# A change to a kernel

A Trainium2 kernel in Tile. Each change is traced through the code before it is run; then its result is given, and at the end why.

## The inputs

From the reference program:

~~~python
D_MODEL = 1024
BATCH = 1
SEQ = 512
DEPTH = 2
DEC_BATCH = 8
DEC_SEQ = 8
PAST_LEN = 4096
PAGE_SIZE = 128
N_EVEN = (DEPTH + 1) // 2
N_ODD = DEPTH // 2
MIX_HALF = D_MODEL // 2
A_WIDTH = MIX_HALF
CONV_W = 3
B_KDIM = 128
B_VDIM = 128
B_HEADS = MIX_HALF // B_VDIM
C_KDIM = 128
C_VDIM = 128
C_HEADS = MIX_HALF // C_VDIM
D_HDIM = 64
D_HEADS = MIX_HALF // D_HDIM
D_WIDTH = D_HEADS * D_HDIM
D_W_RANK = 64
D_A_RANK = 64
D_G_RANK = 128
D_FF = ((8 * D_MODEL // 3 + 127) // 128) * 128
N_MEM = 256
X_HEADS = 4
X_HDIM = D_MODEL // X_HEADS
CHUNK = 64
NORM_EPS = 1e-6
RWKV_GN_EPS = 64e-5
ROPE_BASE = 10000.0
EVEN_SIZES = (A_WIDTH, A_WIDTH, A_WIDTH, B_HEADS * B_KDIM, B_HEADS * B_KDIM, B_HEADS * B_VDIM, B_HEADS * B_VDIM)
C_SIZES = (C_HEADS * C_KDIM, C_HEADS * C_KDIM, C_HEADS * C_VDIM, C_HEADS * C_VDIM)
D_SIZES = (D_WIDTH, D_WIDTH, D_WIDTH, D_W_RANK, D_A_RANK, D_G_RANK)
EVEN_IN = sum(EVEN_SIZES)
C_IN = sum(C_SIZES)
D_IN = sum(D_SIZES)
ODD_IN = C_IN + D_IN
~~~

The reference program's inputs, by name, type and shape:

~~~text
x_prompt: float32 [1, 512, 1024]
x_sample: float32 [8, 8, 1024]
state_conv: float32 [1, 8, 2, 512]
state_hgrn: float32 [1, 8, 4, 128, 128]
state_ret: float32 [1, 8, 4, 128, 128]
state_rwkv: float32 [1, 8, 8, 64, 64]
state_shift: float32 [1, 8, 1792]
cache_mem_k: float32 [2, 8, 256, 4, 256]
cache_mem_v: float32 [2, 8, 256, 4, 256]
mem_prompt: float32 [1, 256, 1024]
ffn1_norm: float32 [2, 1024]
ffn1_w_gu: float32 [2, 1024, 5632]
ffn1_w_down: float32 [2, 2816, 1024]
mix_norm: float32 [2, 1024]
even_w_in: float32 [1, 1024, 3584]
even_w_out: float32 [1, 1024, 1024]
conv_w: float32 [1, 3, 512]
hgrn_lb: float32 [2, 512]
hgrn_gnorm: float32 [1, 512]
odd_w_in: float32 [1, 1024, 3840]
odd_w_out: float32 [1, 1024, 1024]
ret_gnorm: float32 [1, 512]
rwkv_mu: float32 [1, 1792]
rwkv_w0: float32 [1, 512]
rwkv_w2: float32 [1, 64, 512]
rwkv_a0: float32 [1, 512]
rwkv_a2: float32 [1, 64, 512]
rwkv_g2: float32 [1, 128, 512]
rwkv_k_k: float32 [1, 512]
rwkv_k_a: float32 [1, 512]
rwkv_r_k: float32 [1, 8, 64]
rwkv_lnx_g: float32 [1, 512]
rwkv_lnx_b: float32 [1, 512]
xattn_norm: float32 [2, 1024]
mem_norm: float32 [2, 1024]
xattn_wq: float32 [2, 1024, 1024]
xattn_wkv: float32 [2, 1024, 2048]
xattn_wo: float32 [2, 1024, 1024]
ffn2_norm: float32 [2, 1024]
ffn2_w_gu: float32 [2, 1024, 5632]
ffn2_w_down: float32 [2, 2816, 1024]
final_norm: float32 [1024]
~~~

## The kernel

This version passes the check below. Parts that the changes do not touch are left out, as marked.

~~~python
import math
from contextlib import ExitStack
import ml_dtypes
import numpy as np
import concourse.bass as bass
import concourse.tile as tile
from concourse import mybir
F32 = mybir.dt.float32
F32R = mybir.dt.float32r
U8 = mybir.dt.uint8
BF16 = mybir.dt.bfloat16
AF = mybir.ActivationFunctionType
# ... lines 13 to 20 left out
T = TP + NB * TS
# ... lines 22 to 30 left out
IN_SHAPES = {
# ... lines 32 to 37 left out
    'odd_w_in': (1, 1024, 3840), 'odd_w_out': (1, 1024, 1024), 'ret_gnorm': (1, 512), 'rwkv_mu': (1, 1792),
# ... lines 39 to 122 left out
class Net:
    def __init__(self, ctx, tc, a, o):
# ... lines 125 to 127 left out
        self.wp = sb("weights", 2)
        self.kp = sb("chunks", 1)
        self.sp = sb("small", 4)
        self.dp = ctx.enter_context(tc.tile_pool(name="dram", bufs=1, space=bass.MemoryType.DRAM))
        self.pd = ctx.enter_context(tc.tile_pool(name="pd", bufs=2, space=bass.MemoryType.PSUM))
        self.pm = ctx.enter_context(tc.tile_pool(name="pm", bufs=4, space=bass.MemoryType.PSUM))
        self.bufs = dict(m=7, g0=6, g1=6, t0=3, t1=3)
        self.n = 0
        self.tmp = 't'
        self.lane = 0
# ... lines 138 to 140 left out
    def ct(self, tag, dt=F32):
        if tag in ('g', 't'):
            tag += str(self.lane)
        return self.kp.tile([P, T], dt, tag=tag, bufs=self.bufs[tag], name=self.nm(tag))
    def ct2(self, lane, dt=F32):
        return self.kp.tile([P, 2, T], dt, tag=f"x{lane}", bufs=4, name=self.nm("x"))
    def pair(self, dt=F32):
        return self.kp.tile([P, 2, T], dt, tag="y", bufs=6, name=self.nm("y"))
    def two(self, paired, dt=F32R):
        if not paired:
            return self.ct('m', dt), self.ct('m', dt)
        t = self.pair(dt)
        return t[:, 0], t[:, 1]
    def tt(self):
        return self.ct(self.tmp)
    def small(self, w, dt=F32, tag=None, bufs=4):
        if tag == 'S0':
            return self.sp.tile([P, w], dt, tag=tag, bufs=bufs, name=self.nm("S0"))
        return self.sp.tile([P, w], dt, tag=f"{tag or 's'}_{w}_{self.lane}", bufs=bufs, name=self.nm("s"))
    def psd(self):
        return self.pd.tile([P, 2, 512], F32, tag="d", name=self.nm("pd"))
    def psm(self, lane=None):
        lane = self.lane if lane is None else lane
        return self.pm.tile([P, 512], F32, tag=f"m{lane}", bufs=2, name=self.nm("pm"))
    @staticmethod
    def v2(ap):
        return ap.rearrange("p (a n) -> p a n", a=2)
# ... lines 168 to 188 left out
    def setup_rest(self):
        nc, a = self.nc, self.a
        vecs = [self.load_vecs('a', ['mix_norm', 'xattn_norm', 'mem_norm', 'ffn2_norm', 'final_norm', 'conv_w', 'hgrn_lb',
                                     'hgrn_gnorm', 'ret_gnorm'], nc.sync),
# ... lines 193 to 195 left out
        def rest():
            for turn in vecs:
                turn()
            lv = self.ct('m').bitcast(BF16)[:, :8 * P]
# ... lines 200 to 208 left out
    def raw(self):
        return self.wp.tile([P, 2048], F32, tag="raw", bufs=2, name=self.nm("raw"))
# ... lines 211 to 227 left out
    def load_vecs(self, tag, names, queue):
        nc, a = self.nc, self.a
        raw = self.ct('m')[:, :P]
        vec = self.cp.tile([P, 16 if tag == 'n' else P], F32, tag=f"vc{tag}", name=f"vec{tag}")
        r = 0
        for n in names:
# ... lines 234 to 238 left out
            queue.dma_start(raw[r:r + k], ap)
            self.vo[n] = (vec, r)
            r += k
        def turn():
            ps = self.psd()[:, 0]
            nc.tensor.transpose(ps[:, :r], raw[:r], self.ident[:r, :r])
            nc.scalar.copy(vec[:, :r], ps[:, :r])
        return turn
    def vec(self, name, i, n=1):
        t, o = self.vo[name]
        return t[:, o + i:o + i + n]
    def unit(self, *srcs, ksplit=False):
# ... lines 251 to 253 left out
        raw = self.raw()[:, :nk * cols].rearrange("p (k f) -> p k f", k=nk)
        c = 0
        for s in srcs:
            nc.sync.dma_start(raw[:, :, c:c + s.shape[1]], s.rearrange("(k p) f -> p k f", p=P))
            c += s.shape[1]
        out = []
        if ksplit:
            for k in range(0, nk, nk // 2):
                h = self.wp.tile([P, nk // 2, cols], F32R, tag="wh", bufs=3, name=self.nm("wh"))
                l = self.wp.tile([P, nk // 2, cols], F32R, tag="wl", bufs=3, name=self.nm("wl"))
                nc.scalar.copy(h, raw[:, k:k + nk // 2])
                nc.vector.tensor_sub(l, raw[:, k:k + nk // 2], h.bitcast(F32))
                out.append((h, l))
            return out
        step = 1024 // nk // P * P
        for c in range(0, cols, step):
            n = nk * step
            h = self.wp.tile([P, 1024], F32R, tag="wh", bufs=3, name=self.nm("wh"))
            l = self.wp.tile([P, 1024], F32R, tag="wl", bufs=3, name=self.nm("wl"))
            h, l = (t[:, :n].rearrange("p (k f) -> p k f", k=nk) for t in (h, l))
            nc.scalar.copy(h, raw[:, :, c:c + step])
            nc.vector.tensor_sub(l, raw[:, :, c:c + step], h.bitcast(F32))
            out += [(h[:, :, m:m + P], l[:, :, m:m + P]) for m in range(0, step, P)]
        return out
    def mm3(self, w, xin):
        nc = self.nc
        wh, wl = w
        ps = self.psd()
        nk = len(xin)
        for k, (xh, xl) in enumerate(xin):
            for w, xs in ((wh, (xh, xl)), (wl, (xh,))):
                for xi, x in enumerate(xs):
                    for hf in range(2):
                        nc.tensor.matmul(
                            ps[:, hf, :TH], w[:, k], x[:, hf * TH:(hf + 1) * TH],
                            start=(k == 0 and w is wh and xi == 0), stop=(k == nk - 1 and w is wl))
        return ps[:, :, :TH]
    def product(self, ps, w, x, more=False):
        (wh, wl), (xh, xl) = w, x
# ... lines 293 to 301 left out
    def form_hi(self, xf, f, j, src, g=None):
# ... lines 303 to 305 left out
        else:
            self.nc.scalar.activation(h, src, AF.Identity, scale=g)
# ... lines 308 to 313 left out
    def token_blocks(self, c, name, base):
# ... lines 315 to 317 left out
        g, x = self.vec(name, base + c), self.xT[:, c]
# ... lines 319 to 321 left out
    def token_sums(self, xf):
        nc, (name, base) = self.nc, self.xg
        x = [[self.xT[:, c, hs] for hs in (slice(0, TH), slice(TH, T))] for c in range(KD)]
        g = [self.vec(name, base + c) for c in range(KD)]
        d, four = {}, range(4)
        def first():
            xf.update({f: self.token_tiles(f, False) for f in ('T1', 'T2', 'T4')})
            d['t'] = [self.v2(self.ct('g1')) for _ in four]
            for j in four:
                nc.vector.tensor_sub(d['t'][j][:, 0], x[2 * j][1], x[2 * j][0])
                nc.scalar.activation(d['t'][j][:, 0], d['t'][j][:, 0], AF.Identity, scale=g[2 * j])
# ... lines 333 to 363 left out
    def split(self, x, tag='y'):
# ... lines 365 to 367 left out
        else:
            h, l = self.ct(tag, F32R), self.ct(tag, F32R)
# ... lines 370 to 372 left out
    def norm_chunk(self, c, name, base, squares=True):
        nc = self.nc
        x = self.xT[:, c]
        g = self.vec(name, base + c)
        if c == 0:
            self.xn = []
            self.acc = self.kp.tile([P, T], F32, tag="acc", bufs=1, name=self.nm("acc"))
        if name[:3] == 'ffn':
            self.token_blocks(c, name, base)
        elif name != 'final_norm':
            t = self.ct2(c % 2, F32R)
            h, l = t[:, 0], t[:, 1]
            nc.scalar.activation(h, x, AF.Identity, scale=g)
            nc.vector.scalar_tensor_tensor(l, x, g, h.bitcast(F32), ALU.mult, ALU.subtract)
            self.xn.append((h, l))
        else:
# ... lines 389 to 391 left out
            nc.scalar.activation(h, x, AF.Identity, scale=g)
            self.xn.append(h)
        if squares:
            self.square(c, nc.vector if name == 'final_norm' and c == KD - 1 else nc.gpsimd)
    def square(self, c, eng):
        nc, x = self.nc, self.xT[:, c]
        sq = self.tt() if c else self.acc
# ... lines 399 to 404 left out
        ps = self.psm()
        for i, t0 in enumerate(self.TOK):
            self.nc.tensor.matmul(ps[:, i * g:(i + 1) * g], sq[:, t0:t0 + P], rhs)
        return ps[:, :5 * g]
    def inv_rms(self, sq, rhs, scale, eps):
        ps = self.column_sums(sq, rhs)
        rs = self.small(ps.shape[1])
        self.rsqrt(rs, ps, scale, eps)
        return rs
    def rsqrt(self, rs, x, scale, eps):
# ... lines 415 to 417 left out
        if scale is None:
            nc.vector.tensor_scalar(ms, x, 1e-24, None, ALU.max)
            nc.scalar.activation(st, ms, AF.Sqrt)
        else:
            nc.scalar.activation(st, x, AF.Sqrt, scale=scale, bias=eps)
            nc.vector.tensor_scalar(ms, x, scale, eps, ALU.mult, ALU.add)
# ... lines 424 to 426 left out
        nc.vector.tensor_scalar(t, t, -0.5, 1.5, ALU.mult, ALU.add)
        nc.vector.tensor_mul(rs, rs, t)
    def inv_rms_all(self, sq, lhsT, scale, eps, out, t, paired=False):
        nc = self.nc
        ps = [self.psm(1 if paired else None), self.psm(1 if paired else None)]
# ... lines 432 to 434 left out
        for hf, hs in enumerate(half):
            nc.scalar.activation(t[:, hs], ps[hf][:, :TH], AF.Ln, scale=scale, bias=self.eps[:, int(eps != EPS):][:, :1])
        nc.scalar.activation(out, t, AF.Exp, scale=-0.5)
        nc.vector.scalar_tensor_tensor(t, out, -0.5 * scale, out, ALU.mult, ALU.mult)
        for hf, hs in enumerate(half):
            nc.vector.scalar_tensor_tensor(t[:, hs], ps[hf][:, :TH], eps / scale, t[:, hs], ALU.add, ALU.mult)
        nc.vector.scalar_tensor_tensor(out, t, 1.5, out, ALU.add, ALU.mult)
        return out
    def norm_finish(self, paired=False):
        self.rstd = self.kp.tile([P, T], F32, tag="rstd", bufs=1, name=self.nm("rstd"))
        self.inv_rms_all(self.acc, self.cst('one').to_broadcast([P, P]), 1.0 / D, EPS, self.rstd, self.tt(),
                         paired)
    def ffn(self, l, which, nxt, begin=None, then=None):
# ... lines 448 to 451 left out
        def loads():
            rest.append(then())
# ... lines 454 to 457 left out
        def gate_up(m0, hid, downs):
            z = []
            half = lambda n, t: self.v2(z[n])[:, t]
            rs = lambda t: self.v2(self.rstd)[:, t]
            def gate(n, t, a, b, s):
                if not z:
                    z.extend(self.ct('g') for _ in range(2))
                if t is None:
                    nc.vector.tensor_mul(self.v2(z[n]), a, self.v2(self.rstd))
# ... lines 467 to 471 left out
            def gated(n=None):
                for t in z if n is None else z[n:n + 1]:
                    nc.scalar.activation(t, t, AF.Silu)
                for t in z if n is None else z[n:n + 1]:
                    nc.gpsimd.tensor_mul(t, t, self.rstd)
            def up(n, t, a, b, s):
                if t is None:
                    nc.vector.tensor_mul(self.v2(z[n]), a, self.v2(z[n]))
# ... lines 480 to 484 left out
            def done():
                for t in z:
                    hid.append(self.split(t, next(tags)))
            wg, wu = gu[:, m0 * P:(m0 + 2) * P], gu[:, (KF + m0) * P:(KF + m0 + 2) * P]
            if m0 == 0:
                ts = [lambda n=n: steps[n]() for n in range(8)]
                st.plain(wg, x, gate, [[ts[0]], [ts[1]], [], [ts[2], lambda: gated(0)]], {2: finish, 3: loads} if then else {1: finish}, False)
                st.plain(wu, x, up, [[], [lambda: gated(1), ts[3]], [ts[4]], [ts[5]]], {}, True)
                st.waiting += [(9, ts[6]), (10, done), (11, ts[7])]
                return
            st.seven(wg, x, gate, gated, 3, 10, downs[0], {})
            st.seven(wu, x, up, done, 5, 9, downs[1], {6: lambda: rest.pop()()} if then and m0 == 2 else {})
        def down(c0, c1, hid, last):
            def add(m, ps):
                self.add_x(m, ps, 0.5)
                return (lambda: nxt(m)) if last else None
            return [st.full(dn[c0 * P:c1 * P, m * P:(m + 1) * P], hid, c1 - c0, m, add) for m in range(KD)]
        parts = [(0, 2), (2, 6), (6, 10), (10, 14), (14, 18), (18, 22)]
        left = []
        for c0, c1 in parts:
            hid = []
            at = [{5: 1}, {1: 1, 4: 1}, {1: 1, 4: 1}, {0: 1, 2: 1, 4: 1}] if left else [{}, {}]
            at = [{k: [left.pop(0) for _ in range(n)] for k, n in d.items()} for d in at]
            for m0 in range(c0, c1, 2):
                gate_up(m0, hid, at[m0 - c0:m0 - c0 + 2])
            left = down(c0, c1, hid, c1 == KF)
        st.tail(left, 2)
        st.prime()
        if begin:
            begin()
        x.update(self.xf)
        steps.extend(self.token_sums(x))
        st.emit()
    def col_scale(self, ps):
        t = self.tt()
        self.nc.vector.tensor_mul(self.v2(t), ps, self.v2(self.rstd))
        return t
    def half_tanh(self, ps):
        nc = self.nc
        z, t = self.tt(), self.tt()
        nc.vector.tensor_mul(self.v2(z), ps, self.v2(self.rstd_h))
        nc.scalar.activation(t, z, AF.Tanh)
        return z, t
    def silu_of(self, ps):
        z, t = self.half_tanh(ps)
        out = self.ct('m')
        self.nc.vector.scalar_tensor_tensor(out, t, 1.0, z, ALU.add, ALU.mult)
        return out
    def half_rstd(self):
        self.rstd_h = self.kp.tile([P, T], F32, tag="acc", bufs=1, name=self.nm("rh"))
        self.nc.scalar.mul(self.rstd_h, self.rstd, 0.5)
    def token_major(self, x, tag, scale=None, sample=True):
        nc = self.nc
        ps = self.psm()
        if not isinstance(x, list):
            x = [x[:, c * P:min(T, (c + 1) * P)] for c in range(5)]
        for c in range(4):
            if isinstance(x[c], tuple):
                for r, half in enumerate(x[c]):
                    nc.tensor.matmul(ps[r * 64:(r + 1) * 64, c * P:(c + 1) * P], half, self.ident)
            else:
                nc.tensor.transpose(ps[:, c * P:(c + 1) * P], x[c], self.ident)
        v = self.ct(tag)
        if scale is None:
            nc.scalar.copy(v[:, :TP], ps)
        else:
            nc.scalar.activation(v[:, :TP], ps, AF.Identity, scale=scale[0])
        return (v, self.token_major_s(x[4], scale)) if sample else v
    def token_major_s(self, x, scale=None):
        nc = self.nc
        ps = self.psm()
        nc.tensor.transpose(ps[:64, :P], x, self.ident)
        v = self.small(P, tag="tok", bufs=3)
        if scale is None:
            nc.scalar.copy(v[:64], ps[:64, :P])
        else:
            nc.scalar.activation(v[:64], ps[:64, :P], AF.Identity, scale=scale[1])
        return v
    def linear_heads(self, h, att, atts, qh, ktok, kstok, vtok, vstok, dec, dec_s, s_in, s_out, p_out):
        nc = self.nc
        o = self.ct('g')
        S = None
        for c in range(4):
            cs = slice(c * P, (c + 1) * P)
            ps = self.psm()
            nc.tensor.matmul(ps[:, :P], vtok[:, cs], att[:, cs], start=True, stop=(c == 0))
            if c:
                nc.tensor.matmul(ps[:, :P], S, qh[:, cs], start=False, stop=True)
            nc.scalar.copy(o[:, cs], ps[:, :P])
            pu = self.psm()
            nc.tensor.matmul(pu[:, :P], ktok[:, cs], vtok[:, cs])
            Sn = self.small(P, tag="S", bufs=2)
            if c == 0:
                nc.vector.tensor_copy(Sn, pu[:, :P])
            else:
                nc.vector.scalar_tensor_tensor(Sn, S, dec(c), pu[:, :P], ALU.mult, ALU.add)
            S = Sn
        nc.sync.dma_start(p_out, S)
        s0 = []
        for hf in range(2):
            s0.append(self.small(512, tag="S0", bufs=2).rearrange("p (b v) -> p b v", b=4))
            nc.sync.dma_start(s0[hf], s_in[hf * 4:(hf + 1) * 4].rearrange("b k v -> k b v"))
        ps = self.psm()
        nc.tensor.matmul(ps[:, :64], vstok[:64], atts[:64])
        pi = self.psm()
        for b in range(NB):
            nc.tensor.matmul(pi[:, b * TS:(b + 1) * TS], s0[b // 4][:, b % 4], qh[:, TP + b * TS:TP + (b + 1) * TS])
        nc.scalar.copy(o[:, TP:], ps[:, :64])
        nc.vector.tensor_add(o[:, TP:], o[:, TP:], pi[:, :64])
        shp = [64, 4, P]
        for hf in range(2):
            bs = slice(hf * 4, (hf + 1) * 4)
            vm = self.ct('g')[:64, :512].rearrange("p (b v) -> p b v", b=4)
            nc.gpsimd.tensor_mul(vm, vstok[:64].unsqueeze(1).to_broadcast(shp),
                                 self.cst('bm')[:64, bs].unsqueeze(2).to_broadcast(shp))
            pu = self.psm()
            nc.tensor.matmul(pu, kstok[:64], vm.rearrange("p b v -> p (b v)"))
            if isinstance(dec_s, float):
                nc.gpsimd.tensor_scalar(s0[hf], s0[hf], dec_s, None, ALU.mult)
            else:
                nc.gpsimd.tensor_mul(s0[hf], s0[hf], dec_s[:, bs].unsqueeze(2).to_broadcast([P, 4, P]))
            sv = s0[hf].rearrange("p b v -> p (b v)")
            nc.vector.tensor_add(sv, sv, pu)
            nc.sync.dma_start(s_out[bs].rearrange("b k v -> k b v"), s0[hf])
        return o
    def head_norm(self, o, gn, sg):
        nc = self.nc
        sq = self.ct('g')
        nc.scalar.activation(sq, o, AF.Square)
        rs = self.inv_rms_all(sq, self.cst('one').to_broadcast([P, P]), 1.0 / P, EPS, self.ct('g'), self.tt())
        nc.vector.scalar_tensor_tensor(o, o, gn, rs, ALU.mult, ALU.mult)
        nc.vector.tensor_mul(sg, o, sg)
        return sg
    def gla(self, h, q, f, k, vt):
        nc, a, o_ = self.nc, self.a, self.o
        vtok, vstok = vt
        R, att = self.ct('g'), self.ct('g')
        for li in range(8):
            s = LEVELS[li - 1] if li else 0
            n = T if s <= 4 else TP
            if li:
                w = lambda t: t[:, :n].rearrange("p (b two s) -> p b two s", two=2, s=s)
                Z = self.ct('g')
                zv, qv, kv, fv, rv = w(Z), w(q), w(k), w(f), w(R)
                nc.vector.tensor_mul(zv[:, :, 1], qv[:, :, 1], fv[:, :, 1])
                if s == 1:
                    nc.scalar.copy(zv[:, :, 0], kv[:, :, 0])
                else:
                    nc.vector.tensor_mul(zv[:, :, 0], kv[:, :, 0], rv[:, :, 0])
            zl, zr = (Z, Z) if li else (k, q)
            ps = self.psm()
            for c in range(4):
                cs = slice(c * P, (c + 1) * P)
                nc.tensor.matmul(ps[:, cs], zl[:, cs], zr[:, cs])
            c4 = lambda t: t.rearrange("p (c n) -> p c n", c=4)
            if li:
                m = self.level[:, li]
                nc.vector.copy_predicated(c4(att[:, :TP]), m.unsqueeze(1).to_broadcast([P, 4, P]), c4(ps))
            else:
                nc.vector.tensor_mul(c4(att[:, :TP]), self.ident.unsqueeze(1).to_broadcast([P, 4, P]), c4(ps))
            if s <= 4:
                pss = self.psm()
                nc.tensor.matmul(pss[:64, :64], zl[:, TP:], zr[:, TP:])
                if li:
                    nc.vector.copy_predicated(att[:64, TP:], m[:64, :64], pss[:64, :64])
                else:
                    nc.vector.tensor_mul(att[:64, TP:], self.ident[:64, :64], pss[:64, :64])
            if li:
                shp = [P, n // (2 * s), s]
                if s == 1:
                    nc.scalar.activation(rv[:, :, 1], fv[:, :, 0], AF.Copy, scale=0.0, bias=1.0)
                    nc.scalar.copy(rv[:, :, 0], fv[:, :, 1])
                else:
                    nc.vector.tensor_mul(rv[:, :, 0], rv[:, :, 0], fv[:, :, 1, s - 1:s].to_broadcast(shp))
# ... lines 659 to 666 left out
    def even_mixer(self, filler, nxt):
# ... lines 668 to 670 left out
        self.half_rstd()
        xn = self.xn
        w_in, w_out = a['even_w_in'][0], a['even_w_out'][0]
        lb = self.cp.tile([P, 5, 4], F32, name="lb")
        a0, a1 = self.vec('hgrn_lb', 0, 4), self.vec('hgrn_lb', 4, 4)
# ... lines 676 to 683 left out
        nc.vector.tensor_scalar(c1, mx, -0.5, 0.5, ALU.mult, ALU.add)
        nc.vector.tensor_scalar(c0, mx, 0.5, 0.5, ALU.mult, ALU.add)
        nc1 = e0
        nc.vector.tensor_scalar(nc1, mx, 0.5, -0.5, ALU.mult, ALU.add)
        col = lambda g, h: w_in[:, g * 512 + h * P:g * 512 + (h + 1) * P]
        def proj(h):
            self.lane = h % 2
            uf, uq = self.unit(col(4, h), col(3, h))
            _, t = self.half_tanh(self.mm3(uf, xn))
            fk = self.pair()
            f, k = fk[:, 0], fk[:, 1]
            nc.vector.tensor_scalar(f, t, c1[:, h:h + 1], c0[:, h:h + 1], ALU.mult, ALU.add)
            nc.vector.tensor_scalar(k, t, nc1[:, h:h + 1], c1[:, h:h + 1], ALU.mult, ALU.add)
            q = self.silu_of(self.mm3(uq, xn))
            ui, ug = self.unit(col(5, h), col(6, h))
            vt = self.token_major(self.col_scale(self.mm3(ui, xn)), 'm')
            sg = self.silu_of(self.mm3(ug, xn))
            return q, f, k, vt, sg
        def mix(h, q, f, k, vt, sg):
            self.lane = h % 2
            heads.append(self.head_norm(self.gla(h, q, f, k, vt), self.vec('hgrn_gnorm', h), sg))
        heads = []
        mix(0, *proj(0))
        mix(1, *proj(1))
        p = proj(2)
        self.lane = 1
# ... lines 710 to 712 left out
        st = self.vec('state_conv', 0, 64).rearrange("p (b t c) -> p b t c", b=NB, t=2)
        for hp in range(2):
            uv, uc, ub = (self.unit(w_in[:, g * 512 + hp * 256:g * 512 + (hp + 1) * 256]) for g in (0, 2, 1))
            for j in range(2):
                ch = 2 * hp + j
                v = self.col_scale(self.mm3(uv[j], xn))
                c = self.col_scale(self.mm3(uc[j], xn))
                ext = self.tt()
# ... lines 721 to 728 left out
                cv = self.tt()
                w = [self.vec('conv_w', 4 * i + ch) for i in range(3)]
                nc.scalar.activation(cv[:, :TP], ext[:, :TP], AF.Identity, scale=w[0])
                nc.scalar.activation(s8(cv), xs[:, :, :TS], AF.Identity, scale=w[0])
                for i in (1, 2):
                    nc.vector.scalar_tensor_tensor(cv[:, :TP], ext[:, i:i + TP], w[i], cv[:, :TP], ALU.mult, ALU.add)
                    nc.vector.scalar_tensor_tensor(s8(cv), xs[:, :, i:i + TS], w[i], s8(cv), ALU.mult, ALU.add)
                b = self.col_scale(self.mm3(ub[j], xn))
                y = self.tt()
                nc.vector.tensor_mul(y, b, cv)
                y_a[ch] = self.split(y)
        ps = self.psm()
# ... lines 741 to 745 left out
        mix(2, *p)
        self.lane = 0
        self.out_proj(w_out[:512], [y_a[c] for c in range(4)], None)
        p = proj(3)
        self.lane = 0
        mem = filler()
        next(mem), next(mem)
        mix(3, *p)
        self.lane = 0
# ... lines 755 to 757 left out
    def out_proj(self, w, ys, nxt):
        cols = 256 if len(ys) > 1 else 1024
        for c0 in range(0, D, cols):
            for j, u in enumerate(self.unit(w[:, c0:c0 + cols])):
                c = c0 // P + j
                self.add_x(c, self.mm3(u, ys), 1.0)
                if nxt:
                    nxt(c)
    def rope(self, ps, out):
        nc = self.nc
        t, sw = self.tt(), self.tt()
        nc.vector.tensor_mul(self.v2(t), ps, self.v2(self.cosr))
        nc.scalar.copy(self.v2(sw)[:64], ps[64:])
        nc.scalar.copy(self.v2(sw)[64:], ps[:64])
# ... lines 772 to 774 left out
    def retention(self, h, q, k, vt):
        nc, a, o_ = self.nc, self.a, self.o
        gam = 1.0 - 2.0 ** (-5 - h)
        c4 = lambda t: t[:, :TP].rearrange("p (c n) -> p c n", c=4)
        shp = [P, 4, P]
        qd = self.small(P, tag="wa", bufs=1)
        nc.sync.dma_start(qd, a['c_blob'][:, COFF['qdec'][0] + h * P:COFF['qdec'][0] + (h + 1) * P])
        nc.vector.tensor_mul(c4(q), c4(q), qd.unsqueeze(1).to_broadcast(shp))
        qs = q[:, TP:].rearrange("p (b i) -> p b i", b=NB)
        nc.vector.tensor_mul(qs, qs, qd[:, :TS].unsqueeze(1).to_broadcast([P, NB, TS]))
        ps = self.psm()
        for c in range(4):
            cs = slice(c * P, (c + 1) * P)
            nc.tensor.matmul(ps[:, cs], k[:, cs], q[:, cs])
        att = self.ct('g')
        nc.vector.scalar_tensor_tensor(c4(att), c4(ps), self.cst('kinv')[:, h:h + 1],
                                       self.msk('tri').unsqueeze(1).to_broadcast(shp), ALU.mult, ALU.mult)
        pss = self.psm()
        nc.tensor.matmul(pss[:64, :64], k[:, TP:], q[:, TP:])
        nc.vector.scalar_tensor_tensor(att[:64, TP:], pss[:64, :64], self.cst('kinv_s')[:64, h:h + 1],
                                       self.msk('s8')[:64, 64:], ALU.mult, ALU.mult)
        ktok, kstok = self.token_major(k, 'g', (self.cst('kdec')[:, h:h + 1], self.cst('kdec_s')[:64, h:h + 1]))
        return self.linear_heads(h, att, att[:, TP:], q, ktok, kstok, vt[0], vt[1], lambda c: gam ** 128, gam ** 8,
                                 a['state_ret'][0, :, h], o_['ret_s'][0, :, h], o_['ret_p'][0, 0, h])
    def shift_mix(self, ps, ci, dst):
        nc = self.nc
        e, d = self.tt(), self.tt()
        nc.vector.tensor_mul(self.v2(e), ps, self.v2(self.rstd))
        nc.vector.tensor_sub(d[:, 1:], e[:, :T - 1], e[:, 1:])
        s8 = lambda t: t[:, TP:].rearrange("p (b t) -> p b t", b=NB)
        st = self.vec('state_shift', 0, 112).rearrange("p (b c) -> p b c", b=NB)
        nc.vector.tensor_scalar(d[:, :1], e[:, :1], -1.0, None, ALU.mult)
        nc.vector.tensor_sub(s8(d)[:, :, 0], st[:, :, ci], s8(e)[:, :, 0])
        if dst is None:
            dst = self.kp.tile([P, T], F32, tag="rstd", bufs=1, name="sgd")
        nc.vector.scalar_tensor_tensor(dst, d, self.vec('rwkv_mu', ci), e, ALU.mult, ALU.add)
# ... lines 811 to 813 left out
    def halves(self, lhsT, rhs):
        out = []
        for hf in range(2):
            ps = self.psm()
            self.nc.tensor.matmul(ps[:, :TH], lhsT, rhs[:, hf * TH:(hf + 1) * TH])
            out.append((slice(hf * TH, (hf + 1) * TH), ps[:, :TH]))
        return out
    Q = (slice(0, 64), slice(64, 128))
    def prep(self, j, w_in):
        col = lambda g: w_in[:, 2048 + g * 512 + j * P:2048 + g * 512 + (j + 1) * P]
        ur, uk = self.unit(col(0), col(1))
        uv, = self.unit(col(2))
        rk = self.pair() if j >= 2 else None
        r, kd = (self.ct('g'), self.ct('g')) if rk is None else (rk[:, 0], rk[:, 1])
        v = self.ct('m')
        for ci, u, t in ((j, ur, r), (4 + j, uk, kd), (8 + j, uv, v)):
            self.shift_mix(self.mm3(u, self.xn), ci, t)
        return r, kd, v
    def inv_norm(self, sq, out, ms, t):
        nc = self.nc
        for hs, ps in self.halves(self.cst('bo64'), sq):
            nc.vector.tensor_scalar(ms[:, hs], ps, 1e-24, None, ALU.max)
        nc.scalar.activation(t, ms, AF.Ln)
        nc.scalar.activation(out, t, AF.Exp, scale=-0.5)
        nc.vector.scalar_tensor_tensor(t, out, -0.5, out, ALU.mult, ALU.mult)
        nc.vector.tensor_mul(t, t, ms)
        nc.vector.scalar_tensor_tensor(out, t, 1.5, out, ALU.add, ALU.mult)
    def decays(self, j, r, kd, v):
        nc = self.nc
        vec = lambda n: self.vec('rwkv_' + n, j)
# ... lines 844 to 849 left out
        for hs, ps in self.halves(wa[:64], self.la[:64]):
            nc.scalar.activation(lw[:, hs], ps, AF.Tanh, scale=0.5, bias=self.lh[:, j:j + 1])
        nc.vector.tensor_scalar(lw, lw, LOG_DECAY / 2, LOG_DECAY / 2, ALU.mult, ALU.add)
        for hs, ps in self.halves(wa[64:], self.la[64:]):
            nc.scalar.activation(a[:, hs], ps, AF.Tanh, scale=0.5, bias=self.lh[:, 4 + j:5 + j])
        nc.vector.tensor_scalar(a, a, 0.5, 0.5, ALU.mult, ALU.add)
        nc.scalar.activation(kk, kd, AF.Identity, scale=vec('k_k'))
# ... lines 857 to 859 left out
        nc.vector.tensor_scalar(G, a, -1.0, vec('k_a'), ALU.add, ALU.mult)
        nc.vector.scalar_tensor_tensor(tk, G, 1.0, kd, ALU.add, ALU.mult)
        nc.gpsimd.tensor_mul(a, a, kk)
        nc.vector.tensor_tensor_scan(G, self.msk('reset'), lw, 0.0, ALU.mult, ALU.add)
# ... lines 864 to 866 left out
        nc.scalar.activation(G, G, AF.Exp, scale=-1.0)
# ... lines 868 to 875 left out
        nc.vector.scalar_tensor_tensor(bonus, r, vec('r_k'), tk, ALU.mult, ALU.mult)
        for hs, ps in self.halves(self.cst('bo64'), bonus):
# ... lines 878 to 883 left out
    def slots(self, n):
        return self.slot[self.lane][n]
# ... lines 886 to 895 left out
        ps = self.psm()
# ... lines 897 to 911 left out
    def blocks(self, A, X, work):
# ... lines 913 to 918 left out
        for b in range(1, 4):
            nc.vector.scalar_tensor_tensor(diag, ab[:, b], m4[:, b:b + 1], diag, ALU.mult, ALU.add)
# ... lines 921 to 968 left out
    def delta(self, j, d):
# ... lines 970 to 1000 left out
        vt = lambda c, q: vp[q.start // 64][:, c * 64:(c + 1) * 64]
# ... lines 1002 to 1006 left out
        ps = self.psm()
# ... lines 1008 to 1012 left out
        self.nine(lambda c, q: (full(Aak, c), vt(c, q)), lambda cs, ps: nc.scalar.copy(M[:, cs], ps))
        kv = S('t0')
        ps = self.pairs(8, lambda c, q: (full(kt, c), vt(c, q)), self.psm())
# ... lines 1016 to 1034 left out
        for c in range(8):
            e = E[:, c:c + 1]
            if c:
# ... lines 1038 to 1043 left out
                nc.vector.scalar_tensor_tensor(zk, z, e, kv[:, c * 64:(c + 1) * 64], ALU.mult, ALU.add)
# ... lines 1045 to 1048 left out
            nc.vector.scalar_tensor_tensor(nxt, pz, e, zk, ALU.mult, ALU.add)
            for q in Q:
                out = po[q, c * 64:(c + 1) * 64]
                nc.tensor.matmul(out, vt(c, q), full(Ark, c), start=True, stop=False)
# ... lines 1053 to 1056 left out
        ps = self.psm()
# ... lines 1058 to 1062 left out
        ps = self.psm()
# ... lines 1064 to 1071 left out
        ps = self.pairs(1, lambda _, q: (ut[:, 64:], self.ident[:, q]), self.psm())
        for par, q in enumerate(Q):
            nc.vector.tensor_add(U[par][q, TP:], U[par][q, TP:], ps[q])
        ps = self.psm()
        for q in Q:
            nc.tensor.matmul(ps[q, :64], vt(8, q), full(Ark, 8), start=True, stop=False)
            nc.tensor.matmul(ps[q, :64], half(U, 8, q), full(Arb, 8), start=False, stop=True)
        nc.vector.tensor_add(o[:, TP:], ps[:, :64], ut[:, :64])
        ps = self.psm()
        shp = [64, NB, 64]
        for n, (lhs, src, x) in enumerate(((k8, vp, S('x1')), (bt[:, TP:], U, S('x3')))):
            x = x[:, :TP]
            for par, q in enumerate(Q):
                nc.gpsimd.tensor_mul(x[q].rearrange("p (b v) -> p b v", b=NB),
                                     src[par][q, TP:].unsqueeze(1).to_broadcast(shp),
                                     self.cst('bm')[q].unsqueeze(2).to_broadcast(shp))
            for q in Q:
                nc.tensor.matmul(ps[q], lhs[q], x[q], start=(n == 0), stop=(n == 1))
        nc.vector.tensor_add(s0, s0, ps)
        s3 = s0.rearrange("p (b v) -> p b v", b=NB)
        nc.gpsimd.tensor_mul(s3, s3, E[:, 8:].unsqueeze(2).to_broadcast([P, NB, 64]))
        ps = self.psm()
        for g in range(4):
            nc.tensor.transpose(ps[:, g * P:(g + 1) * P], s0[:, g * P:(g + 1) * P], self.ident)
        nat = S('x1')
        nc.scalar.copy(nat[:, :TP], ps)
        for b2 in range(2):
            for par in range(2):
                nc.sync.dma_start(self.state_rows(o_['rwkv_s'], j, b2, par), nv(nat)[Q[b2], :, par])
        d['o'] = o
    def delta_out(self, j, d):
        nc = self.nc
        o, S = d['o'], self.slots
        g2 = self.small(P, tag="wa", bufs=1)
        nc.sync.dma_start(g2, self.a['rwkv_g2'][0, :, j * P:(j + 1) * P])
        vec = lambda n: self.vec('rwkv_' + n, j)
        for hs, ps in self.halves(self.cst('bo64'), o):
            nc.vector.scalar_tensor_tensor(o[:, hs], ps, -1.0 / 64, o[:, hs], ALU.mult, ALU.add)
        sq = S('x0')
        nc.scalar.activation(sq, o, AF.Square)
        rs = self.inv_rms_all(sq, self.cst('bo64'), 1.0 / 64, GN_EPS, S('x1'), S('x2'))
        nc.vector.scalar_tensor_tensor(o, o, vec('lnx_g'), rs, ALU.mult, ALU.mult)
        nc.vector.scalar_tensor_tensor(o, o, vec('lnx_b'), d['bonus'], ALU.add, ALU.add)
        y = self.ct('m')
        for hs, ps in self.halves(g2, self.sgd):
            nc.vector.tensor_mul(y[:, hs], o[:, hs], ps)
        return y
    def odd_mixer(self, filler, nxt):
        nc, a, o = self.nc, self.a, self.o
        self.tmp = 't'
        self.lane = 0
        self.norm_finish()
        self.half_rstd()
        xn = self.xn
        w_in, w_out = a['odd_w_in'][0], a['odd_w_out'][0]
        tabs = []
        for n in range(2):
            self.lane = n
            t = self.ct('g')
            nc.sync.dma_start(t, a['c_rope'][:, n * T:(n + 1) * T])
            nc.vector.tensor_mul(t, t, self.rstd)
            tabs.append(t)
        self.cosr, self.sinr = tabs
        col = lambda g, h: w_in[:, g * 512 + h * P:g * 512 + (h + 1) * P]
        ys = []
        raw, ds, yd = {}, {}, {}
        self.slot = [{}, {}]
        def proj(h):
            uq, uk = self.unit(col(0, h), col(1, h))
            qk = self.pair()
            q = self.rope(self.mm3(uq, xn), qk[:, 0])
            k = self.rope(self.mm3(uk, xn), qk[:, 1])
            uv, ug = self.unit(col(2, h), col(3, h))
            vt = self.token_major(self.col_scale(self.mm3(uv, xn)), 'm')
            return q, k, vt, self.silu_of(self.mm3(ug, xn))
        def mix(h, q, k, vt, sg):
            ys.append(self.head_norm(self.retention(h, q, k, vt), self.vec('ret_gnorm', h), sg))
        def low_rank():
            self.sh = self.cp.tile([P, 126], F32, tag="edge", bufs=1, name="sh")
            self.lh = self.cp.tile([P, 8], F32, name="lh")
            nc.scalar.mul(self.lh[:, :4], self.vec('rwkv_w0', 0, 4), 0.5)
            nc.scalar.mul(self.lh[:, 4:], self.vec('rwkv_a0', 0, 4), 0.5)
            self.la = self.kp.tile([P, T], F32, tag="acc", bufs=1, name="la")
            uw, = self.unit(w_in[:, 3584:3712])
            self.shift_mix(self.mm3(uw, xn), 12, self.la)
            nc.scalar.activation(self.la[:64], self.la[:64], AF.Tanh)
        def gate():
            ug, = self.unit(w_in[:, 3712:3840])
            self.sgd = self.shift_mix(self.mm3(ug, xn), 13, None)
            nc.scalar.activation(self.sgd, self.sgd, AF.Tanh, scale=0.5)
            nc.vector.tensor_scalar(self.sgd, self.sgd, 0.5, 0.5, ALU.mult, ALU.add)
            ps = self.psm()
            nc.tensor.transpose(ps[:126, :P], self.sh, self.ident)
            sht = self.small(P, tag="tok", bufs=3)
            nc.scalar.copy(sht[:126], ps[:126, :P])
            nc.sync.dma_start(o['shift_p'][0, 0].rearrange("(c p) -> c p", p=P), sht[:14])
            nc.sync.dma_start(o['shift_s'][0].rearrange("b (c p) -> (b c) p", p=P), sht[14:126])
        def decay(j):
            self.slot[j] = {f't{i}': self.ct('t') for i in range(3)}
# ... lines 1171 to 1187 stand in the diff
            self.lane = n
            wide = [self.ct2(n) for _ in range(4)]
            self.slot[n].update({f'x{i}': wide[i // 2][:, i % 2] for i in range(8)})
            self.slot[n].update({f't{i}': self.ct('t') for i in range(3)})
        for pair in ((0, 1), (2, 3)):
            for j in pair:
                self.lane = j % 2
                self.delta(j, ds[j])
            for j in pair if pair[0] == 0 else ():
                self.lane = j % 2
                ds[j + 2] = self.decays(j + 2, *raw[j + 2])
            for j in pair:
                self.lane = j % 2
                yd[j] = self.delta_out(j, ds[j])
        self.lane = 0
        self.out_proj(w_out[:512], ys, None)
        self.run(filler())
        self.out_proj(w_out[512:], [self.split(yd[j]) for j in range(4)], nxt)
    def mem_stats(self):
        nc = self.nc
        raw = self.raw()
        nc.sync.dma_start(raw.rearrange("p (m d) -> p m d", m=2), self.a['mem_prompt'][0].rearrange("(m p) d -> p m d", p=P))
        ss = self.small(2)
        junk = [self.tt(), self.tt()]
        parts = self.small(4)
        for m in range(2):
            for hf in range(2):
                nc.scalar.activation(junk[hf][:, :512], raw[:, m * D + hf * 512:m * D + (hf + 1) * 512], AF.Square,
                                     accum_out=parts[:, 2 * m + hf:2 * m + hf + 1])
        pv = parts.rearrange("p (m h) -> p m h", m=2)
        nc.vector.tensor_add(ss, pv[:, :, 0], pv[:, :, 1])
        self.mem_rs = self.cp.tile([P, 2], F32, name="mem_rs")
        self.rsqrt(self.mem_rs, ss, 1.0 / D, self.eps[:, 0:1])
    def wkv(self, l):
        nc, a, o = self.nc, self.a, self.o
        raw = self.raw()
        nc.sync.dma_start(raw.rearrange("p (m d) -> p m d", m=2), a['mem_prompt'][0].rearrange("(m p) d -> p m d", p=P))
        mem = []
        for c in range(0, KD, 4):
            ps = self.psd()
            for k in range(4):
                for m in range(2):
                    nc.tensor.transpose(ps[:, k // 2, (k % 2 * 2 + m) * P:(k % 2 * 2 + m + 1) * P],
                                        raw[:, m * D + (c + k) * P:m * D + (c + k + 1) * P], self.ident)
            for k in range(4):
# ... lines 1233 to 1235 left out
                ks, g = slice(k % 2 * MEM, (k % 2 + 1) * MEM), self.vec('mem_norm', l * KD + c + k)
                nc.scalar.activation(h[:, ks], ps[:, k // 2, ks], AF.Identity, scale=g)
                nc.vector.scalar_tensor_tensor(lo[:, ks], ps[:, k // 2, ks], g, h[:, ks].bitcast(F32), ALU.mult,
                                               ALU.subtract)
                mem.append((h[:, ks], lo[:, ks]))
            yield
        w = a['xattn_wkv'][l]
        for u in range(8):
# ... lines 1244 to 1254 left out
            for m in range(2):
                nc.scalar.activation(st[:, m * 256:(m + 1) * 256], ps[:, m, :256], AF.Identity,
                                     scale=self.mem_rs[:, m:m + 1])
# ... lines 1258 to 1260 left out
    def load_keys(self, src):
        raw = self.raw().rearrange("p (m d) -> p m d", m=2)
        self.nc.sync.dma_start(raw, src.rearrange("(m p) h d -> p m (h d)", p=P))
        return raw
    def load_values(self, src):
        out = []
        for m in range(2):
            t = self.ct2(m)[:, :, :512]
            self.nc.sync.dma_start(t, src[m * P:(m + 1) * P].rearrange("m (g h) d -> m g (h d)", g=2))
            out.append(t)
        return lambda m, c, n: out[m][:, c // 4, (c % 4) * P:(c % 4) * P + n]
    def keys_T(self, raw, tag, split=False):
        nc = self.nc
        out = []
        for g in range(2):
            kt = self.wp.tile([P, 1024], F32R if split else F32, tag=tag, bufs=3, name=self.nm("kt"))
            ps = self.psd()
            for i in range(4):
                for m in range(2):
                    c = 2 * i + g
                    nc.tensor.transpose(ps[:, i // 2, (i % 2) * MEM + m * P:(i % 2) * MEM + (m + 1) * P],
                                        raw[:, m, c * P:(c + 1) * P], self.ident)
            if split:
                lo = [self.ct('t1', F32R)[:, :512] for _ in range(2)] if g else [
# ... lines 1285 to 1288 left out
                out.append((kt, lo))
            else:
                nc.scalar.copy(kt[:, :512], ps[:, 0])
                nc.vector.tensor_copy(kt[:, 512:], ps[:, 1])
                out.append(kt)
# ... lines 1294 to 1299 left out
        nc.vector.tensor_reduce(mx, ps, AX.X, ALU.max, negate=True)
        nc.scalar.activation(dst, ps, AF.Exp, bias=mx, accum_out=sm)
# ... lines 1302 to 1306 left out
    def xattn(self, l, nxt):
        nc, a, o = self.nc, self.a, self.o
        self.tmp = 't'
        self.lane = 0
        self.norm_finish()
        rs = self.ct('t')
        nc.scalar.mul(rs, self.rstd, 1.0 / 16)
        q = []
        qs = self.ct('t')[:, :512].rearrange("p (c t) -> p c t", c=KD)
        for m0 in range(0, KD, 2):
            u = self.unit(a['xattn_wq'][l][:, m0 * P:(m0 + 2) * P])
            for j in range(2):
                t = self.ct('g')
                nc.vector.tensor_mul(self.v2(t), self.mm3(u[j], self.xn), self.v2(rs))
                nc.gpsimd.tensor_copy(qs[:, m0 + j], t[:, TP:])
                q.append([x[:, :TP] for x in self.two(m0 < 6)])
                self.split_to(*q[-1], t[:, :TP])
        kt = self.keys_T(self.load_keys(o['mem_k_p'][l, 0]), "wl", True)
        raw = self.load_keys(o['mem_v_p'][l, 0])
        v = []
        for m in range(2):
            v.append([self.ct2(m, F32R)[:, :, :512] for _ in range(2)])
            self.split_to(*v[m], raw[:, m].rearrange("p (g d) -> p g d", g=2))
        pairs = ((0, 0), (0, 1), (1, 0))
        out = {}
        def prompt_head(h):
            self.lane = 0
            pr = [self.ct('g')[:, :512].rearrange("p (t m) -> p t m", t=2) for _ in range(2)]
# ... lines 1335 to 1343 left out
            for m in range(2):
# ... lines 1345 to 1347 left out
                pT.append([self.ct('g', F32R)[:, :TP], self.ct('t', F32R)[:, :TP]])
                self.split_to(*pT[m], ps)
            for d in range(2):
# ... lines 1351 to 1356 left out
                out[c] = self.two(h > 0) if c != 1 else (self.ct('m', F32R), self.ct('g1', F32R))
                self.split_to(*(t[:, :TP] for t in out[c]), ps)
        so = []
        def sample_group(b):
            self.lane = 1
# ... lines 1362 to 1369 left out
            pr = self.ct('g')
# ... lines 1371 to 1383 left out
            if j == 0:
                so.append(self.small(512, tag="S0", bufs=2)[:, :MEM])
                nc.vector.tensor_scalar(so[g], ps, r, None, ALU.mult)
            else:
                nc.vector.scalar_tensor_tensor(so[g], ps, r, so[g], ALU.mult, ALU.add)
# ... lines 1389 to 1392 left out
        self.lane = 1
# ... lines 1394 to 1401 left out
        self.lane = 0
        xs = [out[c] for c in range(KD)]
        for m0 in range(0, KD, 2):
            u = self.unit(a['xattn_wo'][l][:, m0 * P:(m0 + 2) * P])
            for j in range(2):
                self.add_x(m0 + j, self.mm3(u[j], xs), 1.0)
                nxt(m0 + j)
    def add_x(self, c, ps, s):
        x = self.v2(self.xT[:, c])
        self.nc.vector.scalar_tensor_tensor(x, ps, s, x, ALU.mult, ALU.add)
# ... lines 1412 to 1416 left out
    def finish(self):
        nc, o = self.nc, self.o
        self.lane = 0
        rs = self.inv_rms(self.acc, self.cst('one'), 1.0 / D, self.eps[:, 0:1])
        for i, t0 in enumerate((0, 128, 256, 384, 512)):
            n = min(P, T - t0)
            col = rs[:, i:i + 1]
            if i in (2, 3):
                self.lane = 3 - i
# ... lines 1426 to 1429 left out
            for c in range(KD):
                nc.tensor.transpose(ps[c // 4][:n, (c % 4) * P:(c % 4 + 1) * P], self.xn[c][:, t0:t0 + n], self.ident)
            y = self.ct2(i % 2)[:, :, :512] if i < 4 else self.raw()[:, :D].rearrange("p (a d) -> p a d", a=2)
# ... lines 1433 to 1436 left out
            nc.scalar.activation(y[:n, 0], ps[0][:n], AF.Identity, scale=col[:n])
# ... lines 1438 to 1441 left out
class Stream:
# ... lines 1443 to 1445 left out
        self.last, self.waiting, self.pending = {}, [], []
# ... lines 1447 to 1454 left out
    def entry(self, form, run, hook=None):
        if 'n' not in form:
            form.update(n=len(self.forms), tag=RING[len(self.forms) % 2])
            self.forms.append(form)
        form['last'] = len(self.entries)
        self.entries.append(dict(form=form, run=run, hook=hook, posts=self.pending))
        self.pending = []
        return len(self.entries) - 1
    def load(self, u):
        src = u['src']
        nk = src.shape[0] // P
        raw = self.net.raw()[:, :nk * 256].rearrange("p (k f) -> p k f", k=nk)
        self.nc.sync.dma_start(raw, src.rearrange("(k p) f -> p k f", p=P))
        u['raw'] = raw
    def sums(self, u, step):
        net, eng = self.net, self.nc.vector
        v = u['raw'].rearrange("p (j two) f -> p two j f", two=2)
# ... lines 1472 to 1476 left out
        f[n] = net.ct('t1' if step else 'g')[:, :512].rearrange("p (j f) -> p j f", f=P)
# ... lines 1478 to 1481 left out
    def seven(self, src, x, put, done, early, late, downs, hooks):
        nc, net = self.nc, self.net
        u = dict(src=src, steps=0, parts={}, first=len(self.forms))
        self.units.append(u)
        d = {}
        bank = lambda n, lane: d.setdefault(n, (net.psm(lane) if lane < 2 else net.psd()[:, 0])[:, :TH])
        def p1():
            s, s_ = (net.v2(net.ct('t0')) for _ in range(2))
# ... lines 1490 to 1500 left out
        self.waiting = [(q - 7, fn) for q, fn in self.waiting]
        self.waiting += posts
        for i, (f, b, lane) in enumerate(order):
            def run(w, f=f, b=b, lane=lane):
                more = b in d
                net.product(bank(b, lane), w, x[f], more)
# ... lines 1507 to 1512 left out
    def plain(self, src, x, put, posts, hooks, single):
        net = self.net
        u = dict(src=src, steps=4, first=len(self.forms))
        self.units.append(u)
        for n in range(2):
            d = {}
            for k in range(2):
                def make(tag, n=n, k=k):
                    v = u['raw'].rearrange("p (j two) f -> p two j f", two=2)
# ... lines 1522 to 1534 left out
                                self.nc.tensor.matmul(d['ps'][t][:, :TH], (wh, wh, wl)[i][:, j], xs[i == 1][:, j],
                                                      start=(k + j + i == 0), stop=(k == 1 and j == 3 and i == 2))
                e = self.entry(dict(make=make), run, hooks.get(2 * n + k))
                self.entries[e]['posts'] += posts[2 * n + k]
            if single:
                for t in range(2):
                    self.pending.append(lambda n=n, d=d, t=t: put(n, t, d['ps'][t][:, :TH], None, None))
            else:
                self.pending.append(lambda n=n, d=d: put(n, None, d['pd'][:, :, :TH], None, None))
    def full(self, src, xin, nk, m, add):
        nc, net = self.nc, self.net
        d = dict(src=src)
        def make(tag):
            return self.form(d['raw'], tag)
# ... lines 1549 to 1558 left out
        return dict(d=d, form=dict(make=make, down=d), run=run, add=lambda: add(m, d['ps'][:, :, :TH]))
    def load_down(self, d):
# ... lines 1561 to 1563 left out
        d['raw'] = t
    def place(self, job):
        self.downs.append(job['d'])
        self.entry(job['form'], job['run'])
        self.pending.append(job['add'])
    def tail(self, jobs, mid):
        for job in jobs[:2]:
            e = self.entry(job['form'], lambda w, r=job['run']: r(w, 0, mid))
            self.downs.append(job['d'])
# ... lines 1573 to 1575 left out
        for job in jobs[2:]:
            self.downs.append(job['d'])
            self.entry(job['form'], job['run'])
        e = len(self.entries) - len(jobs)
        for i, job in enumerate(jobs):
            if i < len(jobs) - 1:
                self.entries[e + i + 1]['posts'].append(job['add'])
            else:
                self.final = job['add']
# ... lines 1585 to 1640 left out
        after = lambda name, l: lambda c: n.norm_chunk(c, name, l * KD)
# ... lines 1642 to 1663 left out
~~~

## The check

Each version is built for the chip and then run in the instruction-level simulator with its race detector on. The run must end, and the outputs must be finite and agree with the reference within bounds. A version can fail by a data race, a semaphore race, a deadlock, NaN or inf, wrong values, a read of memory that it has not written, or a refusal by the build. The simulator fills memory that was never written with NaN and refuses most reads of bytes that still belong to an earlier tile. Tile gives a tile its slot at its first write; tiles of one tag take their slots in the order in which the code first writes them, while other ready work may be reordered; a deadlock over slots is found when the kernel is built. The race detector takes semaphore waits and drains, with what follows from them, as order. Queue order serves between TensorE's matmuls and transposes, except in the row-tile case below; on another engine it does not order a compute instruction's write after an earlier compute instruction's read, whatever the distance. It also counts as data races, when nothing orders them, two engines on one PSUM bank and 32-partition quadrant, reads included; two matmuls from different row tiles of one tiling mode into one bank and quadrant; and two Pool instructions in which different Q7 cores both read or both write the same 16 partitions, the cores being counted from each operand's start partition. A wait on an engine's compute instruction covers its earlier compute instructions. Most reads of SBUF or PSUM bytes last written under another tensor's name are refused, padding included.

## Change 1, to the kernel above

~~~diff
--- before.py
+++ after.py
@@ -1171,17 +1171,23 @@
             self.slot[j].update({f'g{i}': self.ct('g') for i in range(2, 6)})
             ds[j] = self.decays(j, *raw[j])
             self.slot[j].update(g0=raw[j][0], g1=raw[j][1])
-        for h in range(4):
-            self.lane = h % 2
+        for h in range(2):
+            self.lane = h
             mix(h, *proj(h))
         self.lane = 0
+        low_rank()
+        raw[0] = self.prep(0, w_in)
+        decay(0)
+        self.lane = 1
+        for h in (2, 3):
+            mix(h, *proj(h))
+        raw[1] = self.prep(1, w_in)
+        decay(1)
+        self.lane = 0
         ys = [self.split(y) for y in ys]
-        low_rank()
-        for j in range(4):
+        for j in (2, 3):
             self.lane = j % 2
             raw[j] = self.prep(j, w_in)
-            if j < 2:
-                decay(j)
         self.lane = 0
         gate()
         for n in range(2):
~~~

### Trace

1. The hunk, in diff order.
 - The loop over four heads becomes `for h in range(2)` with `self.lane = h`: lanes 0 and 1, tags g0/g1, t0/t1, m, y.
 - `low_rank()` moves up, before heads 2 and 3. It writes `self.sh`, `self.lh`, and `self.la` (tag "acc", one slot).
 - `raw[0] = self.prep(0, w_in)` and `decay(0)` move up on lane 0: tags t0, g0, m, pd "d".
 - Heads 2 and 3 run with `self.lane = 1`, then `prep(1)` and `decay(1)` on lane 1.
 - `ys = [self.split(y) ...]` now follows `decay(1)`.
 - The last loop is `for j in (2, 3)`, without `decay`.

2. Heads 0 and 1. Head 0 ran on lane 0 and head 1 on lane 1 before as well. `proj` and `mix` take the same tags in the same order. Nothing changes in this piece.

3. Names and indices. `raw[j]`, `ds[j]` and `self.slot[j]` are written for j = 0 and 1 by `decay`, and `raw` for 2 and 3 by the last loop. `decay(0)` needs `self.la` and `self.lh`, and `low_rank()` precedes it in the code. `decay(1)` runs on lane 1, as `j % 2` gave. `ys` is appended in order 0, 1, 2, 3, so `out_proj(w_out[:512], ys, None)` gets the same order. No index is stale.

4. Tag y. `split` on its default tag and `prep` for j >= 2 take pairs. The heads' `qk` pairs die with their head. Four splits plus two `rk` pairs make six against `bufs=6`, provided `split` takes one pair each; its branch is left out. The order of splits before `prep(2)` is kept, so this tag is as full as before at the end.

5. Tag "acc". Question: is its single slot free when `low_rank()` writes `self.la`? `half_rstd` makes `self.rstd_h = self.kp.tile([P, T], F32, tag="acc", bufs=1, ...)`. `low_rank` makes `self.la = self.kp.tile([P, T], F32, tag="acc", bufs=1, name="la")`. The readers of `rstd_h` are in `half_tanh`: `nc.vector.tensor_mul(self.v2(z), ps, self.v2(self.rstd_h))`, which `silu_of` calls once per head, at the end of `proj(h)`. Formerly all four calls came before `low_rank()`. Now two come after it, for h = 2 and h = 3. A tile gives up its slot after all its accessors, so `rstd_h` keeps the slot until `silu_of` of head 3. The first write of `la` is the last line of `shift_mix`, `nc.vector.scalar_tensor_tensor(dst, d, ..., e, ALU.mult, ALU.add)` with `dst` = `la`. It must wait for head 3's gate.

6. Question: can heads 2 and 3 be run ahead of the blocked write, since other ready work may be reordered? The tags they need have to be followed.
 - Tag t0, three slots. `low_rank`'s `shift_mix` (ci = 12) writes e12 and d12 with `e, d = self.tt(), self.tt()` on lane 0. The blocked write reads both, so two of the three slots stay held.
 - `prep(0)` calls `shift_mix` for ci = 0, 4, 8, still on lane 0. For ci = 0, e0 takes the third slot. d0 is a fourth tile of t0 and waits for e12 or d12. By then t0 is full.
 - For ci = 4, e4 comes after d0 in the same tag, so `nc.vector.tensor_mul(self.v2(e), ps, self.v2(self.rstd))` cannot run. It is the first reader of that product's PSUM tile. The same holds for ci = 8.

7. Tag "d" of `pd`, two slots (`bufs=2`), one taken by each `mm3` through `psd()`.
 - The product of `uw` is read by e12 and released.
 - The product of `ur` is read by e0 and released.
 - The product of `uk` takes a slot and its reader e4 is blocked: one slot held.
 - The product of `uv` takes the other and its reader e8 is blocked: two held.
 - The next tile of this tag is `self.mm3(uq, xn)` in `proj(2)`. It has no slot, and tiles of one tag are first written in code order, so no later `psd` can go in front.

 So `proj(2)` cannot even form its query product, and `silu_of(self.mm3(ug, xn))` of heads 2 and 3 cannot run.

8. The cycle: `la` waits for `rstd_h` to be released; that waits for `half_tanh` of heads 2 and 3; that waits for a `psd` slot; the slots wait for e4 and e8; those wait for t0; t0 waits for e12 and d12; those wait for the write of `la`. Every link rests on printed lines and on tag order. Lane 1 has its own t1, which does not help, since pd "d" is shared by both lanes.

9. Tag g0, six slots. `self.cosr` is a g0 tile, read by `rope` of heads 2 and 3. `prep(0)` takes two more (r, kd) and `decay(0)` takes g2 to g5, four more: 1 + 2 + 4 = 7. Formerly `cosr` had died first and the count was exactly 6. One tile would wait for head 3's `rope`. Alone this might be overcome by running heads 2 and 3 early on lane 1; the lines of `decays` that use the slots are partly left out. It is a second pressure in the same direction.

10. `self.rstd`, tag "rstd", also has one slot, reused by `gate()` through `name="sgd"`. `gate()` still comes after every `col_scale` and every other `shift_mix`, so this one is sound.

11. Could the fault show instead as a read of another tile's bytes? That would need `la` to be written into the slot while `rstd_h` still has readers. The release follows all accessors, so the write waits and no bytes are taken over. No race arises either, since nothing past the block is issued.

12. Weighing: the cycle of step 8 does not depend on schedule, because it runs through one-slot and full tags in forced order. The g0 excess is the lesser fault. The forecast is a deadlock over slots, found when the kernel is built.

Verdict before the run: it deadlocks (chance of passing: 3 in 100).

### Result

The version deadlocked.

~~~text
DeadlockException: Deadlock detected!
Tile x3328_22198 (needed by I-22209, InstDMACopy from kernel.py::981) is waiting for a slot of tag 'x0' of pool 'chunks' (bufs=4); all of that tag's slots are held by x2918_19472, x2926_19542, x2932_19606, x2938_19670.
Tile x3335_22205 (needed by I-22742, InstDMACopy from kernel.py::981) is waiting for a slot of tag 'x1' of pool 'chunks' (bufs=4); all of that tag's slots are held by x2922_19507, x2929_19574, x2935_19638, x2940_19677.
Tile s3461_23275 (needed by I-23276, InstDMACopy from kernel.py::845) is waiting for a slot of tag 'wa_128_0' of pool 'small' (bufs=1); all of that tag's slots are held by s3104_20691.
Tile s3203_21359 (needed by I-21360, InstDMACopy from kernel.py::781) is waiting for a slot of tag 'wa_128_1' of pool 'small' (bufs=1); all of that tag's slots are held by s3142_21001.
Tile S03224_21417 (needed by I-21418, InstDMACopy from kernel.py::586) is waiting for a slot of tag 'S0' of pool 'small' (bufs=2); all of that tag's slots are held by S03163_21059, S03164_21061.
Tile la_20424 (needed by I-20486, InstTensorScalarPtr from kernel.py::810) is waiting for a slot of tag 'acc' of pool 'chunks' (bufs=1); all of that tag's slots are held by rh2946_19696.
Tile t03090_20560 (needed by I-20562, InstTensorTensor from kernel.py::803) is waiting for a slot of tag 't0' of pool 'chunks' (bufs=3); all of that tag's slots are held by t03075_20480, t03076_20481, t03089_20559.
Tile raw3188_21231 (needed by I-21232, InstDMACopy from kernel.py::257) is waiting for a slot of tag 'raw' of pool 'weights' (bufs=2); all of that tag's slots are held by raw3127_20873, raw3176_21107.
Tile pd3121_20761 (needed by I-20762, InstMatmult from kernel.py::287) is waiting for a slot of tag 'd' of pool 'pd' (bufs=2); all of that tag's slots are held by pd3091_20568, pd3094_20626.
[cut]
~~~

## Trying a fix

Steps 5 to 8 found it: `la_20424` waits for `rh2946_19696` in 'acc'; `t03090_20560` is e4, behind e12, d12 and e0; pd3121_20761 waits behind pd3091_20568 and pd3094_20626. Step 9's g0 excess may need mending too. The message is cut.

~~~diff
--- before.py
+++ after.py
@@ -523,5 +523,5 @@
         nc = self.nc
         z, t = self.tt(), self.tt()
-        nc.vector.tensor_mul(self.v2(z), ps, self.v2(self.rstd_h))
+        nc.vector.scalar_tensor_tensor(self.v2(z), ps, 0.5, self.v2(self.rstd), ALU.mult, ALU.mult)
         nc.scalar.activation(t, z, AF.Tanh)
         return z, t
@@ -1122,10 +1122,9 @@
         self.lane = 0
         self.norm_finish()
-        self.half_rstd()
         xn = self.xn
         w_in, w_out = a['odd_w_in'][0], a['odd_w_out'][0]
         tabs = []
         for n in range(2):
-            self.lane = n
+            self.lane = 1
             t = self.ct('g')
             nc.sync.dma_start(t, a['c_rope'][:, n * T:(n + 1) * T])
@@ -1182,8 +1181,7 @@
         for h in (2, 3):
             mix(h, *proj(h))
+        ys = [self.split(y) for y in ys]
         raw[1] = self.prep(1, w_in)
         decay(1)
-        self.lane = 0
-        ys = [self.split(y) for y in ys]
         for j in (2, 3):
             self.lane = j % 2
~~~

With the half folded into `half_tanh`, `la` has 'acc' free; `rstd` lives until `gate()`. Both rope tables in g1 leave g0 six tiles for `decay(0)`; a lane 1 head needs at most six in g1. Splitting before `prep(1)` frees four m tiles. The risk is m: head 3 holds five plus what `decays` keeps, likely `v` and `bonus`, exactly seven. That and left-out lines remain uncertain; a pass is likely. Chance of passing: 82 in 100.

The patched version passed the check.

The pass confirms that the patch cures the deadlock, which arises at the build; the version was not run on a chip. The cause's "is e4" is wrong: `t03090_20560` is d0, and e4 comes after it. The g0 and m hunks were not tested alone, and the m count guesses at `decays`. The split no longer follows `decay(1)`, giving up that part of the change. `even_mixer` still calls `half_rstd()`, whose tile no printed line reads.

## Why change 1 failed

Slot lifetimes decide this case; the rule comes from the code and the message: when all slots of a tag are held (one in 'acc'), the first write of its next tile waits for the last access to one of the tiles that hold them, and the build deadlocks if those accesses need slots held behind that write. In the base kernel all four heads came before `low_rank()`, so each read of `rstd_h` preceded `la`, which protected the same lines.

On a chip. The build stops while the instructions are being ordered, so no program exists and nothing reaches a chip.

The trace in hindsight. Steps 5 to 8 decided it, and the waits on 'acc', t0 and pd "d" in the message bear them out. Step 5 calls the first write of `la` the last line of `shift_mix`; it is only the last one printed, since lines 811 to 813 are left out and `gate()` uses a returned value. Step 11 is false in "nothing past the block is issued": la is first written by I-20486, yet raw3127_20873, raw3176_21107 and S03163_21059 already hold slots, so later loads were ordered. Its conclusion that the slot is not taken over stands.

Step 9's g0 count, 1 + 2 + 4 = 7 against 6, recounts correctly. The printed part of the message shows no g0 wait, and that excess alone was not run. The patched version does not have it, since both tables sit in g1 and g0 needs 2 + 4 = 6. Steps 4 and 9 rested partly on left-out lines of `split` and `decays`. Step 3 slips in saying that `decay` writes `raw[j]`: the lines `raw[0] = self.prep(0, w_in)` and `raw[1] = self.prep(1, w_in)` write it, and `decay` only reads it; its conclusion that no index is stale stands.

To carry over. When a block is moved ahead of others, check each tag it writes that can be full at that point, single-slot tags first, for readers of the earlier tiles that now come later in the code, then follow the shared tags (here t0 and pd "d") to see whether those readers can still run.
